# A change to a kernel

A Trainium2 kernel in Tile. Each change is traced through the code before it is run; then its result is given, and at the end why.

## The inputs

From the reference program:

~~~python
D_MODEL = 1024
BATCH = 1
SEQ = 256
DEPTH = 2
GRID_W = 64
CTX_LEN = 256
Q_BLOCK = 128
ROPE_BASE = 10000.0
EPS = 1e-6
MLA_HEADS = 8
MLA_NOPE = 64
MLA_ROPE = 32
MLA_QK = MLA_NOPE + MLA_ROPE
MLA_V = 64
MLA_Q_RANK = 384
MLA_KV_RANK = 256
GQA_HEADS = 8
GQA_KV_HEADS = 2
GQA_GROUP = GQA_HEADS // GQA_KV_HEADS
GQA_DIM = 64
FOUR_GROUPS = 4
FOUR_GROUP_DIM = 128
FOUR_WIDTH = FOUR_GROUPS * FOUR_GROUP_DIM
D_FF = 2816
CONV_W = 3
N_BRANCH = 3
KV_COLS = MLA_KV_RANK + MLA_ROPE + 2 * GQA_KV_HEADS * GQA_DIM
Q_COLS = MLA_Q_RANK + GQA_HEADS * GQA_DIM
FOUR_START = KV_COLS + Q_COLS
GATE_START = FOUR_START + FOUR_WIDTH
IN_COLS = GATE_START + N_BRANCH * D_MODEL
N_MIXERS = 3
D_HEAD = 64
ROT_DIM = D_HEAD // 4
ROPE_THETA = 500000.0
PLE_DIM = 256
RMS_EPS = 1e-6
NEG_INF = -1e30
N_NORMS = 8
A_PAIRS = ((128, 1), (512, 4), (2048, 16))
A_HEADS = 8
A_BLOCK = 64
B_HEADS = 16
B_KV_HEADS = 4
B_RADIUS = 128
B_BLOCK = 128
C_HEADS = 16
NA_ROWS = 8
NA_COLS = 16
NA_QC = 16
def setup_inputs(seed=0):
    out = dict(first_inputs(seed))
    for name, value in second_inputs(seed + 1).items():
        if name != "x":
            out[name + "_2"] = value
    return out
def setup_inputs(seed=0):
    import zlib
    import numpy as np
    out = dict(_drawn_inputs(seed))
    spreads = {}
    factors = {'g_norm1': 8.0,
     'g_norm2': 5.304,
     'g_cq': 8.0,
     'g_ckv': 8.0,
     'g_qn_mla': 8.0,
     'g_kn_mla': 8.0,
     'g_qn_gqa': 8.0,
     'g_kn_gqa': 8.0,
     'conv_b': 6.952,
     'b_sink_2': 8.0,
     'norm_g_2': 8.0}
    for name, (base, spread) in spreads.items():
        noise = np.random.default_rng([zlib.crc32(name.encode()), seed]).standard_normal(out[name].shape)
        drawn = base * np.exp(spread * noise) if base else spread * noise
        out[name] = __import__('jax').numpy.asarray(drawn.astype(out[name].dtype))
    for name, factor in factors.items():
        out[name] = (out[name] * factor).astype(out[name].dtype)
    return out
~~~

## The kernel

This version passes the check below. Parts that the changes do not touch are left out, as marked.

~~~python
from contextlib import ExitStack
import numpy as np
import concourse.bass as bass
import concourse.tile as tile
from concourse import mybir
from concourse._compat import with_exitstack
F32 = mybir.dt.float32
F32R = mybir.dt.float32r
ACTF = mybir.ActivationFunctionType
ALU = mybir.AluOpType
AXX = mybir.AxisListType.X
PSUM = bass.MemoryType.PSUM
D = 1024
KD = 8
SEQ = 256
DFF = 2816
FT = 22
EPS = 1e-6
KV_COLS = 544
GQ0 = 928
FOUR0 = 1440
GATE0 = 1952
CH = 1024
MARK = None
def mk(nc, label):
    if MARK is not None:
        MARK.append((label, nc.get_next_instruction_name()))
def f32(ap):
    return ap.bitcast(F32)
@with_exitstack
def block_kernel(ctx: ExitStack, tc: tile.TileContext, a: dict, out: bass.AP, dump=None):
    nc = tc.nc
    act, dve, pool, pe = nc.scalar, nc.vector, nc.gpsimd, nc.tensor
    const = ctx.enter_context(tc.tile_pool(name="const", bufs=1))
    wraw = ctx.enter_context(tc.tile_pool(name="wraw", bufs=4))
    wsp = ctx.enter_context(tc.tile_pool(name="wsp", bufs=4))
    b1 = ExitStack()
    st = ctx.enter_context(tc.tile_pool(name="st", bufs=6))
    macc = b1.enter_context(tc.tile_pool(name="macc", bufs=1))
    xtp = b1.enter_context(tc.tile_pool(name="xtp", bufs=1))
    pmm = ctx.enter_context(tc.tile_pool(name="pmm", bufs=6, space=PSUM))
    ptp = ctx.enter_context(tc.tile_pool(name="ptp", bufs=2, space=PSUM))
    def mmt():
        return pmm.tile([128, 512], F32, tag="mm", name="mm")
    def tpt():
        return ptp.tile([128, 512], F32, tag="tp", name="tp")
    axt, mdt = mmt, mmt
    def stat(n=1):
        return st.tile([128, n], F32, tag=f"s{n}", name=f"s{n}")
    ident = const.tile([128, 128], F32, name="ident")
    nc.sync.dma_start(out=ident, in_=a["k_ident"])
    ones = const.tile([128, 128], F32, name="ones")
    dve.memset(ones, 1.0)
    mhalf = const.tile([128, 16], F32, name="mhalf")
    dve.memset(mhalf, -0.5)
    def rows_to_cols(name, srcs):
        n = sum(s.shape[0] for s in srcs)
        r = wraw.tile([128, CH], F32, tag="raw", name="raw")
        at = 0
        for s in srcs:
            nc.sync.dma_start(out=r[at:at + s.shape[0], :128], in_=s)
            at += s.shape[0]
        return n, r
    def cols_from(name, n, r):
        p = tpt()
        pe.transpose(p[:, :n], r[:n, :128], ident[:n, :n])
        c = const.tile([128, n], F32, name=name)
        dve.tensor_copy(c, p[:, :n])
        return c
    def r128(ap):
        return ap.rearrange("a (k p) -> (a k) p", p=128)
# ... lines 72 to 74 left out
    def split(hdst, ldst, src):
        act.copy(hdst, src)
        dve.tensor_tensor(ldst, src, f32(hdst), op=ALU.subtract)
    wsps = [wsp]
    def load(w, k0, nk, c0, n):
        raw = wraw.tile([128, CH], F32, tag="raw", name="raw")
# ... lines 81 to 86 left out
        h = wp.tile([128, CH], F32R, tag="wh", name="wh")
        lo = wp.tile([128, CH], F32R, tag="wl", name="wl")
# ... lines 89 to 92 left out
    def mm3(o, lhs, rhs, start, stop):
        pe.matmul(o, lhs[0], rhs[0], start=start, stop=False)
        pe.matmul(o, lhs[0], rhs[1], start=False, stop=False)
        pe.matmul(o, lhs[1], rhs[0], start=False, stop=stop)
    def rstd_of(ssq, n, mult, eps, dst=None):
        r = stat(n) if dst is None else dst
        pool.tensor_scalar(r, ssq, mult, eps, op0=ALU.mult, op1=ALU.add)
        pool.tensor_tensor(r, r, mhalf[:, :n], op=ALU.pow)
        return r
    def tok_rstd(src, junk):
        q = stat()
        act.activation(junk, src, ACTF.Square, accum_out=q)
        return rstd_of(q, 1, 1.0 / D, EPS)
    def to_xT_plain(xn, dst, j):
        for half in range(2):
            p = tpt()
            pv = p.rearrange("p (k c) -> p k c", k=4)
            for k in range(4):
                kk = half * 4 + k
                pe.transpose(pv[:, k, :], xn[:, kk * 128:(kk + 1) * 128], ident)
            sl = (slice(None), slice(half * 4, half * 4 + 4), slice(j * 128, j * 128 + 128))
            act.copy(dst[0][sl], pv)
            dve.tensor_tensor(dst[1][sl], pv, f32(dst[0][sl]), op=ALU.subtract)
    def norm_row(wk, src, g, dst, j):
        xn = wk.tile([128, D], F32, tag="xn", name="xn")
        rs = tok_rstd(src, xn)
        dve.scalar_tensor_tensor(xn, src, rs, g, op0=ALU.mult, op1=ALU.mult)
        to_xT_plain(xn, dst, j)
    def norm_mod(wk, src, A, sh, dst, j):
        xn = wk.tile([128, D], F32, tag="xn", name="xn")
        rs = tok_rstd(src, xn)
        dve.tensor_scalar(xn, src, rs, None, op0=ALU.mult)
        for half in range(2):
            p = tpt()
            pv = p.rearrange("p (k c) -> p k c", k=4)
            xg = wk.tile([128, 4, 128], F32, tag="xg", name="xg")
# ... lines 129 to 138 left out
    xbig = [xtp.tile([128, 2 * KD * SEQ], F32R, name=f"xT{i}") for i in "hl"]
    xslot = [0]
    def new_xT(ng):
        if ng == 2:
            return tuple(b.rearrange("p (k t) -> p k t", k=KD) for b in xbig)
        xslot[0] ^= 1
        at = xslot[0] * KD * SEQ
        return tuple(b[:, at:at + KD * SEQ].rearrange("p (k t) -> p k t", k=KD) for b in xbig)
    def grp(pair, i):
        return tuple(p[:, :, i * SEQ:(i + 1) * SEQ] for p in pair)
    def tk(pair, k, j):
        return (pair[0][:, k, j * 128:j * 128 + 128], pair[1][:, k, j * 128:j * 128 + 128])
    def proj_tok(w, c0, n, xs, kts, evac, pre=()):
        nk = CH // n
        ps = [mmt() for _ in xs]
        for k0 in range(0, kts, nk):
            m = min(nk, kts - k0)
            wp = pre.pop(0) if pre else load(w, k0, m, c0, n)
            for p, (pair, j) in zip(ps, xs):
                for k in range(m):
                    mm3(p[:, :n], tk(pair, k0 + k, j), (wp[0][:, k], wp[1][:, k]),
                        k0 + k == 0, k0 + k == kts - 1)
        for i, p in enumerate(ps):
            evac(i, p)
    def bcast_rows(wk, cols, scale, dst):
        for half in range(2):
            p = tpt()
            for k in range(4):
                dg = wk.tile([128, 128], F32, tag="dg", name="dg")
                dve.tensor_scalar(dg, ident, cols[:, half * 4 + k:half * 4 + k + 1], None, op0=ALU.mult)
                pe.matmul(p[:, k * 128:(k + 1) * 128], ones, dg, start=True, stop=True)
            act.activation(dst[:, half * 512:half * 512 + 512], p, ACTF.Copy, scale=scale)
    mcols = [const.tile([128, 48, 2], F32, name=f"mcols{l}") for l in range(2)]
    def mod_rows(sp, cT32, sel, c):
        ps = mdt()
        for k2 in range(4):
            raw = sp.tile([128, 2, 512], F32, tag="mraw", name="mraw")
# ... lines 176 to 181 left out
        row = sp.tile([128, 512], F32, tag="mrow", name="mrow")
# ... lines 183 to 189 left out
    def mod_step(eng, acc, raw, k, s):
        col = cT[:, s, k:k + 1]
        if k == 0:
            eng.tensor_scalar(acc, raw, col, 0.0, op0=ALU.mult, op1=ALU.add)
        else:
            eng.scalar_tensor_tensor(acc, raw, col, acc, op0=ALU.mult, op1=ALU.add)
    def mod_finish(l, accs, f0, nf):
        ps = mdt()
        for i, (s, acc) in enumerate(accs):
            for f in range(nf):
                pe.matmul(ps[:, i * nf + f:i * nf + f + 1], acc[:, f * 128:(f + 1) * 128], ones[:, 0:1],
                          start=True, stop=True)
        for i, (s, acc) in enumerate(accs):
            dve.tensor_tensor(mcols[l][:, f0:f0 + nf, s], ps[:, i * nf:(i + 1) * nf], bmod[:, l, f0:f0 + nf], op=ALU.add)
    def mod_pieces(l, c, vecs):
        accs = []
        def piece(k2):
            raw = wraw.tile([128, CH], F32, tag="raw", name="raw").rearrange("p (k c) -> p k c", k=2)
            nc.sync.dma_start(out=raw, in_=a["w_mod"][l, k2 * 256:(k2 + 1) * 256, c * 512:(c + 1) * 512].rearrange(
                "(k p) c -> p k c", p=128))
            if k2 == 0:
                accs.extend((s, macc.tile([128, 512], F32, tag=f"acc{s}", name="acc")) for s in vecs)
            for k in range(2):
                for s, acc in accs:
                    mod_step(dve, acc, raw[:, k], 2 * k2 + k, s)
            if k2 == 3:
                mod_finish(l, accs, c * 4, 4)
# ... lines 217 to 219 left out
    def tick():
        bg_rate[1] += 1
        if bg and bg_rate[1] % bg_rate[0] == 0:
            bg.pop(0)()
    def flush():
        while bg:
            bg.pop(0)()
    def mod_scale(l, sc0, gn, s, name):
        A = const.tile([128, 8], F32, name=name)
        dve.scalar_tensor_tensor(A, mcols[l][:, sc0:sc0 + 8, s], 1.0, gn[:, l, :], op0=ALU.add, op1=ALU.mult)
        return A
    def brow(pl, name, src, n, q=pool, **kw):
        t = pl.tile([128, n], F32, name=name, **kw)
        q.dma_start(out=t, in_=src[None, :].to_broadcast([128, n]))
        return t
    def ld(pl, name, src, shape, q=pool):
        t = pl.tile(shape, F32, name=name)
        q.dma_start(out=t, in_=src)
        return t
    def small(kv, l):
# ... lines 240 to 245 left out
        def col(name, srcs):
            t = kv.tile([128, 1], F32, name=name)
            at = 0
            for v in srcs:
                n = v.shape[0]
                nc.sync.dma_start(out=t[at:at + n, :], in_=v[:, None])
                at += n
            return t
# ... lines 254 to 257 left out
        r["cq1"] = kv.tile([128, 1], F32, name="cq1")
# ... lines 259 to 263 left out
        def tab(name, rt, g, half):
            w = 2 * half
            t = kv.tile([128, 2, 2 * w], F32, name=name)
            for z, o, src in ((0, 0, 0), (1, 0, half), (1, half, 0)):
                n = w if z == 0 else half
                sl = (slice(None), slice(None), slice(z * w + o, z * w + o + n))
                pool.tensor_tensor(t[sl], rt[sl], g[:, None, src:src + n].to_broadcast([128, 2, n]), op=ALU.mult)
            return t
# ... lines 272 to 275 left out
    rows0 = at0.enter_context(tc.tile_pool(name="rows0", bufs=1))
    mk(nc, 'mods0a')
    x0 = tuple(b.rearrange("p (k t) -> p k t", k=KD) for b in xbig)
    with tc.tile_pool(name="nrm0", bufs=4) as nw, tc.tile_pool(name="start", bufs=8) as sp:
        cT32 = sp.tile([128, 8, 32], F32, name="cT32", bufs=1)
        dve.memset(cT32, 0.0)
        dve.tensor_copy(cT32[:, :, 0:2], cT.rearrange("p s k -> p k s"))
        sel = sp.tile([128, 32], F32, name="sel", bufs=1)
        dve.tensor_reduce(sel, ident.rearrange("p (q r) -> p r q", q=4), axis=AXX, op=ALU.add)
        xnT = nw.tile([128, KD, 2 * SEQ], F32, name="xnT", bufs=1)
        def tok_in(i):
            s = nw.tile([128, D], F32, tag="xin", name="xin")
            nc.sync.dma_start(out=s, in_=[a["ctx"][0], a["x"][0]][i // 2][(i % 2) * 128:(i % 2) * 128 + 128, :])
            xn = nw.tile([128, D], F32, tag="xn", name="xn", bufs=2)
# ... lines 290 to 308 left out
        A1 = [sp.tile([128, 8], F32, name=f"A1{g}", bufs=1) for g in range(2)]
        def apply(half):
            ks = slice(half * 4, half * 4 + 4)
            for g in range(2):
                dve.scalar_tensor_tensor(A1[g][:, ks], mcols[0][:, 8 + half * 4:12 + half * 4, 1 - g], 1.0, gn1[:, 0, ks],
                                         op0=ALU.add, op1=ALU.mult)
            for k in range(half * 4, half * 4 + 4):
                for g in range(2):
                    sl = (slice(None), k, slice(g * SEQ, g * SEQ + SEQ))
                    xg = sp.tile([128, SEQ], F32, tag="xg", name="xg")
                    act.activation(xg, xnT[sl], ACTF.Identity, scale=A1[g][:, k:k + 1], bias=mcols[0][:, k, 1 - g:2 - g])
                    dve.tensor_copy(x0[0][sl], xg)
                    dve.tensor_tensor(x0[1][sl], xg, f32(x0[0][sl]), op=ALU.subtract)
# ... lines 322 to 333 left out
        apply(1)
    mk(nc, 'consts')
    ctx_res = ExitStack()
    def rope(wk, v, H, half, tab, d0):
        w = 2 * half
        t1 = wk.tile([128, 512], F32, tag="rp", name="rp1")[:, :H * w].rearrange("p (h d) -> p h d", h=H)
        t2 = wk.tile([128, 512], F32, tag="rp", name="rp2")[:, :H * w].rearrange("p (h d) -> p h d", h=H)
        src = v[:, :, d0:d0 + w]
        cc, ss = tab[:, 0:w], tab[:, w:2 * w]
        dve.tensor_tensor(t1, src, cc[:, None, :].to_broadcast([128, H, w]), op=ALU.mult)
        dve.tensor_tensor(t2[:, :, :half], v[:, :, d0 + half:d0 + w],
                          ss[:, None, :half].to_broadcast([128, H, half]), op=ALU.mult)
        dve.tensor_tensor(t2[:, :, half:], v[:, :, d0:d0 + half],
                          ss[:, None, half:].to_broadcast([128, H, half]), op=ALU.mult)
        dve.tensor_tensor(src, t1, t2, op=ALU.add)
    def power(dst, src, add, n):
        pool.tensor_scalar(dst, src, 1.0, add, op0=ALU.mult, op1=ALU.add)
        pool.tensor_tensor(dst, dst, mhalf[:, :n], op=ALU.pow)
    flip = [0]
    def evac_any(dst, src, scale=None):
        flip[0] ^= 1
        if flip[0]:
            if scale is None:
                act.copy(dst, src)
            else:
                act.activation(dst, src, ACTF.Copy, scale=scale)
        elif scale is None:
            dve.tensor_copy(dst, src)
        else:
            dve.tensor_scalar(dst, src, scale, None, op0=ALU.mult)
    def transposed(dst_of, blocks, rows, scale=None):
        for i0 in range(0, len(blocks), 4):
            n = min(4, len(blocks) - i0)
            p = tpt()
            pv = p.rearrange("p (k c) -> p k c", k=4)
            for i in range(n):
                pe.transpose(pv[:rows, i, :], blocks[i0 + i], ident)
            evac_any(dst_of(i0, n), pv[:rows, :n, :], scale)
    def pipe(units):
        live = []
        for u in units:
            for g in list(live):
                if next(g, "end") == "end":
                    live.remove(g)
            next(u)
            live.append(u)
            yield
        while live:
            for g in list(live):
                if next(g, "end") == "end":
                    live.remove(g)
            yield
    def pipe_new(units):
        live = []
        for u in units:
            next(u)
            for g in list(live):
                if next(g, "end") == "end":
                    live.remove(g)
            live.append(u)
            yield
        for g in live:
            for _ in g:
                yield
    def attn_units(wk, npr, nk, q_of, k_of, v_of, r_of, dst_of):
        def unit(pr, qt, pts):
            heads = (2 * pr, 2 * pr + 1)
            n = nk * 128
            ss = []
            for h in heads:
                s = mmt()
                pe.matmul(s[:, :n], q_of(h, qt), k_of(h), start=True, stop=True)
                ss.append(s)
            yield
            ps = []
            for h, s in zip(heads, ss):
                nm = stat()
                dve.tensor_reduce(nm, s[:, :n], axis=AXX, op=ALU.max, negate=True)
                dve.tensor_tensor(nm, nm, r_of(h, qt), op=ALU.mult)
                p = wk.tile([128, 768], F32, tag="p", name="p")
                sm = stat()
                act.activation(p[:, :n], s[:, :n], ACTF.Exp, scale=r_of(h, qt), bias=nm, accum_out=sm)
                ps.append((p, sm))
            yield
            if qt == 0:
                pts.extend(wk.tile([128, 4, SEQ], F32, tag="t6", name="pt") for _ in heads)
            for e, (p, sm) in enumerate(ps):
                rc = stat()
                dve.reciprocal(rc, sm)
                dve.tensor_scalar(p[:, :n], p[:, :n], rc, None, op0=ALU.mult)
                transposed(lambda i0, m: pts[e][:, i0:i0 + m, qt * 128:qt * 128 + 128],
                           [p[:, i * 128:(i + 1) * 128] for i in range(nk)], 128)
            if qt == 1:
                yield
                av = axt()
                for kt in range(nk):
                    for e, h in enumerate(heads):
                        pe.matmul(av[e * 64:(e + 1) * 64, :SEQ], v_of(h, kt), pts[e][:, kt, :],
                                  start=kt == 0, stop=kt == nk - 1)
                evac_any(dst_of(pr), av[:, :SEQ])
        out = []
        for pr in range(npr):
            pts = []
            out += [unit(pr, qt, pts) for qt in range(2)]
        return out
    def layer(l, res, qgroups):
        ng = len(qgroups)
        w_in = a["w_in"][l]
        src_in = [a["ctx"][0], a["x"][0]]
        xA = new_xT(2)
        xT = [grp(xA, 0), grp(xA, 1)]
        xq = tuple(p[:, :, qgroups[0] * SEQ:] for p in xA)
        T = ng * SEQ
        at, sm = (at0, small0) if l == 0 else (ExitStack(), None)
        if l == 1:
            mk(nc, f'norm1 l{l}')
            sm = small(at.enter_context(tc.tile_pool(name=f"rows{l}", bufs=1)), l)
            with tc.tile_pool(name=f"nrm{l}", bufs=2) as nw:
                for g in range(2):
                    A = mod_scale(l, 8, gn1, 1 - g, f"A1{l}{g}")
# ... lines 454 to 457 left out
        with ExitStack() as es:
            oes = ExitStack()
            osk = oes.enter_context(tc.tile_pool(name=f"osk{l}", bufs=1, side="right"))
            oT = [{g: osk.tile([128, 4, SEQ], F32, name=f"oT{b}{g}") for g in qgroups} for b in range(3)]
            with at:
                wk = at.enter_context(tc.tile_pool(name=f"atw{l}", bufs=2))
                wp4 = at.enter_context(tc.tile_pool(name=f"atw4{l}", bufs=4))
                kv = at.enter_context(tc.tile_pool(name=f"kv{l}", bufs=1))
                class WK:
                    def tile(self, shape, dt, tag, name):
                        return (wp4 if tag in ("t6", "p") else wk).tile(shape, dt, tag=tag, name=name)
                wq = WK()
                toks = [(g, j) for g in range(2) for j in range(2)]
                qtoks = [(g, j) for g in qgroups for j in range(2)]
                nq = len(qtoks)
                dft_d = sm["dft_d"]
                def lhs(ts):
                    return [(xT[g], j) for g, j in ts]
                kT = kv.tile([128, 8, 512], F32, name="kT")
                vM = kv.tile([128, 4, 8, 64], F32, name="vM")
                qT = {}
                kTg = kv.tile([128, 2, 512], F32, name="kTg")
                vG = kv.tile([128, 4, 128], F32, name="vG")
                qTg = {g: kv.tile([128, 4, SEQ], F32, name=f"qTg{g}") for g in qgroups}
                rcK = kv.tile([128, 4], F32, name="rcK")
                rcQ = kv.tile([128, 4], F32, name="rcQ")
                qkr = kv.tile([128, 4], F32, name="qkr")
                krg = kv.tile([128, 4, 32], F32, name="krg")
                rqM = kv.tile([128, 4, 8], F32, name="rqM")
                rqG = kv.tile([128, 4, 8], F32, name="rqG")
                def latent(p, n, grow, rc, dst, j):
                    xn = wq.tile([128, 768], F32, tag="p", name="lat")
                    q = stat()
                    dve.tensor_tensor(xn[:, :n], p[:, :n], grow, op=ALU.mult)
                    act.activation(xn[:, 384:384 + n], p[:, :n], ACTF.Square, accum_out=q)
                    rstd_of(q, 1, 1.0 / n, EPS, dst=rc)
                    t = tpt()
                    tv = t.rearrange("p (k c) -> p k c", k=4)
                    m = n // 128
                    for k in range(m):
                        pe.transpose(tv[:, k, :], xn[:, k * 128:(k + 1) * 128], ident)
                    sl = (slice(None), slice(0, m), slice(j * 128, j * 128 + 128))
                    act.copy(dst[0][sl], tv[:, :m, :])
                    dve.tensor_tensor(dst[1][sl], tv[:, :m, :], f32(dst[0][sl]), op=ALU.subtract)
                def latent_pair(name):
                    t = wq.tile([128, 2, 3, SEQ], F32R, tag="t6", name=name)
                    return t[:, 0], t[:, 1]
                cT_ = {g: latent_pair("ckv") for g in range(2)}
                def ev_ckv(i, p):
                    g, j = toks[i]
                    kr = krg[:, i:i + 1, :]
                    junk = st.tile([128, 32], F32, tag="j32", name="junk", bufs=2)
                    act.activation(junk, p[:, 256:288], ACTF.Square, accum_out=qkr[:, i:i + 1])
                    dve.tensor_tensor(kr[:, 0], p[:, 256:288], sm["gkr"], op=ALU.mult)
                    latent(p, 256, sm["g_ckv"], rcK[:, i:i + 1], cT_[g], j)
                    if g == 1:
                        rope(wq, kr, 1, 16, sm["rk"][:, j], 0)
# ... lines 515 to 517 left out
                def ev_cq(i, p):
                    g, j = qtoks[i]
                    latent(p, 384, sm["g_cq"], rcQ[:, i:i + 1], qT_[g], j)
# ... lines 521 to 524 left out
                def ev_kvg(i, p):
# ... lines 526 to 528 left out
                    t = wq.tile([128, 768], F32, tag="p", name="kng")
# ... lines 530 to 548 left out
                for i, (g, j) in enumerate(toks):
# ... lines 550 to 555 left out
                    kn = wq.tile([128, 768], F32, tag="p", name="kn").rearrange("p (h d) -> p h d", h=8)
                    sq = wq.tile([128, 768], F32, tag="p", name="sq")[:, :512].rearrange("p (h d) -> p h d", h=8)
# ... lines 558 to 573 left out
                    transposed(lambda i0, n: kT[:96, i0:i0 + n, i * 128:i * 128 + 128],
                               [kn[:, h, :] for h in range(8)], 96, sm["ck"][:96])
                def ev_qg(i, p):
                    g, j = qtoks[i]
                    qr = wq.tile([128, 768], F32, tag="p", name="qr")[:, :512]
                    act.copy(qr.rearrange("p (i b d) -> p b i d", b=2, d=64), p.rearrange("p (b i d) -> p b i d", b=2, d=64))
                    sq = wq.tile([128, 768], F32, tag="p", name="sq")[:, :512]
                    act.activation(sq, p, ACTF.Square)
                    r = rqG[:, i, :]
                    dve.tensor_reduce(r, sq.rearrange("p (h d) -> p h d", h=8), axis=AXX, op=ALU.add)
                    power(r, r, 64 * EPS, 8)
                    if g == 1:
                        rope(wq, qr.rearrange("p (h d) -> p h d", h=8), 8, 32, sm["rgq"][:, j], 0)
                    transposed(lambda i0, n: qTg[g][:, i0:i0 + n, j * 128:j * 128 + 128],
                               [qr[:, z * 128:z * 128 + 128] for z in range(4)], 128, sm["cg0"] if g == 0 else None)
                mk(nc, 'w_in qg')
                proj_tok(w_in, GQ0, 512, lhs(qtoks), KD, ev_qg)
                def up_q(g):
                    qT[g] = kv.tile([128, 8, SEQ], F32, tag="qT", name="qT")
                    pool.memset(qT[g][96:], 0.0)
                    w_q = [load(a["w_uq"][l], 0, 3, c0, 256) for c0 in (0, 256, 512)]
                    for j in range(2):
                        i = qtoks.index((g, j))
                        ps = [mmt(), mmt()]
                        for c in range(3):
                            for k in range(3):
                                mm3(ps[c // 2][:, (c % 2) * 256:(c % 2) * 256 + 256], tk(qT_[g], k, j),
                                    (w_q[c][0][:, k], w_q[c][1][:, k]), k == 0, k == 2)
                        qn = wq.tile([128, 768], F32, tag="p", name="qn")
                        act.copy(qn[:, :512], ps[0])
                        act.copy(qn[:, 512:], ps[1][:, :256])
                        sq = wq.tile([128, 768], F32, tag="p", name="sq")
                        rc = rcQ[:, i:i + 1]
                        act.activation(sq, qn, ACTF.Square, scale=rc)
                        qv = qn.rearrange("p (h d) -> p h d", h=8)
                        r = rqM[:, i, :]
                        dve.tensor_reduce(r, sq.rearrange("p (h d) -> p h d", h=8), axis=AXX, op=ALU.add)
                        power(r, r, 96 * EPS, 8)
                        pool.tensor_scalar(r, r, rc, 0.0, op0=ALU.mult, op1=ALU.add)
                        if g == 1:
                            rope(wq, qv, 8, 16, sm["rq"][:, j], 64)
                        transposed(lambda i0, n: qT[g][:96, i0:i0 + n, j * 128:j * 128 + 128],
                                   [qv[:, h, :] for h in range(8)], 96, (sm["cq1"] if g == 1 else sm["cq0"])[:96])
                mk(nc, 'uq')
                up_q(qgroups[0])
                fx = {}
                def ev_four(i, p):
                    g, j = qtoks[i]
                    if j == 0:
                        fx[g] = wq.tile([128, 2, 512], F32, tag="t6", name="fx")
                    evac_any(fx[g][:, j, :], p)
                mk(nc, 'w_in four')
                proj_tok(w_in, FOUR0, 512, lhs(qtoks), KD, ev_four)
                mk(nc, 'dft')
                dft_l = wq.tile([128, 2, 512], F32, tag="t6", name="dft_l")
                pool.dma_start(out=dft_l, in_=a["k_dft_l"])
                def dft(g, c):
                    p = mmt()
                    for j in range(2):
                        pe.matmul(p, fx[g][:, j, c * 128:(c + 1) * 128], dft_l[:, j, :], start=j == 0, stop=j == 1)
                    mid = wq.tile([128, 512], F32, tag="rp", name="mid")
                    evac_any(mid, p)
                    yield
                    p2 = axt()
                    for z in range(2):
                        pe.matmul(p2[:, :SEQ], dft_d[:, z, :], mid[:, z * 256:(z + 1) * 256], start=z == 0, stop=z == 1)
                    evac_any(oT[2][g][:, c, :], p2[:, :SEQ])
                for _ in pipe_new([dft(g, c) for g in qgroups for c in range(4)]):
                    pass
                for g in qgroups:
                    nk = 2 if g == 0 else 4
                    mk(nc, f'attn {g}')
                    def mla(g=g, nk=nk, q=qT[g]):
                        return attn_units(
                            wq, 4, nk,
                            lambda h, qt: q[:, h, qt * 128:qt * 128 + 128],
                            lambda h: kT[:, h, :nk * 128],
                            lambda h, kt: vM[:, kt, h, :],
                            lambda h, qt: rqM[:, qtoks.index((g, qt)), h:h + 1],
                            lambda pr: oT[0][g][:, pr, :])
                    def gqa(g=g, nk=nk, q=qTg[g]):
                        return attn_units(
                            wq, 4, nk,
                            lambda h, qt: q[:, h % 4, qt * 128:qt * 128 + 128],
                            lambda h: kTg[:, h // 4, :nk * 128],
                            lambda h, kt: vG[:, kt, 64 * (h // 4):64 * (h // 4) + 64],
                            lambda h, qt: rqG[:, qtoks.index((g, qt)), h:h + 1],
                            lambda pr: oT[1][g][:, pr, :])
                    if g != qgroups[-1]:
                        for _ in pipe(mla()):
                            pass
                        up_q(qgroups[1])
                        for _ in pipe(gqa()):
                            pass
                    else:
                        for _ in pipe(mla() + gqa()):
                            pass
            if dump:
                for b in range(3):
                    for g in qgroups:
                        dump(f"oT{b}_{l}_{g}", oT[b][g], [128, 4, SEQ])
            if l == 0:
                for c in range(4, 12):
                    bg.extend(mod_pieces(0, c, (0, 1)))
            yp = es.enter_context(tc.tile_pool(name=f"yp{l}", bufs=1))
            mk(nc, 'merge')
            yT = (yp.tile([128, KD, T], F32R, name="yh"), yp.tile([128, KD, T], F32R, name="yl"))
            with ExitStack() as ms:
                ym = ms.enter_context(tc.tile_pool(name=f"ym{l}", bufs=1))
                yw = ms.enter_context(tc.tile_pool(name=f"yw{l}", bufs=2))
                yacc = ym.tile([128, KD, T], F32, name="yacc")
                for b, wb in enumerate(("w_br_mla", "w_br_gqa", "w_four")):
                    op = (yw.tile([128, 4, T], F32R, tag="oh", name="oh"),
                          yw.tile([128, 4, T], F32R, tag="ol", name="ol"))
                    for i, g in enumerate(qgroups):
                        oi = grp(op, i)
                        split(oi[0], oi[1], oT[b][g])
                    for f2 in range(4):
                        gw = [load(w_in, k0, 4, GATE0 + b * D + f2 * 256, 256) for k0 in (0, 4)]
                        gps = [mmt() for _ in range(2)]
                        for e in range(2):
                            for k in range(KD):
# ... lines 696 to 700 left out
                        for e in range(2):
                            ft = f2 * 2 + e
                            th = yw.tile([128, 512], F32, tag="th", name="th")
                            act.activation(th[:, :T], gps[e][:, :T], ACTF.Tanh, scale=0.5)
                            bp = mmt()
                            for k in range(4):
                                mm3(bp[:, :T],
# ... lines 708 to 712 left out
                            else:
                                t2 = yw.tile([128, 512], F32, tag="t2", name="t2")
# ... lines 715 to 719 left out
            oes.close()
            mk(nc, 'w_o')
            if res is None:
                res = new_res()
# ... lines 724 to 726 left out
            gw_ = es.enter_context(tc.tile_pool(name=f"gt{l}", bufs=2))
            gtb = {}
            for g in qgroups:
                gtb[g] = gw_.tile([128, D], F32, tag="gtb", name="gtb")
                bcast_rows(gw_, mcols[l][:, 16:24, 1 - g], 0.5, gtb[g])
            x2 = new_xT(ng)
            xT2 = {g: grp(x2, i) for i, g in enumerate(qgroups)}
            A2 = {g: mod_scale(l, 32, gn2, 1 - g, f"A2{l}{g}") for g in qgroups}
            ys = [(grp(yT, i), j) for i in range(ng) for j in range(2)]
            for hf in range(2):
                def ev_o(i, p):
                    g, j = qtoks[i]
                    t = gw_.tile([128, 512], F32, tag="t5", name="t5")
                    dve.tensor_tensor(t, p, gtb[g][:, hf * 512:hf * 512 + 512], op=ALU.mult)
                    r = res[g][j][:, hf * 512:hf * 512 + 512]
                    dve.tensor_tensor(r, r, t, op=ALU.add)
                    if hf == 1:
                        norm_mod(gw_, res[g][j], A2[g], mcols[l][:, 24:32, 1 - g], xT2[g], j)
                proj_tok(a["w_o"][l], hf * 512, 512, ys, KD, ev_o)
        return res, x2
    def new_res():
        px = ctx.enter_context(tc.tile_pool(name="resx", bufs=1, side="right"))
        pc = ctx_res.enter_context(tc.tile_pool(name="resc", bufs=1, side="right"))
        return [[p.tile([128, D], F32, name=f"res{g}{j}") for j in range(2)] for g, p in enumerate((pc, px))]
    def conv_ffn(l, res, xT, groups):
        ng = len(groups)
        T = ng * SEQ
# ... lines 754 to 756 left out
        with ExitStack() as es:
            gp = es.enter_context(tc.tile_pool(name=f"gT{l}", bufs=1))
            fw = es.enter_context(tc.tile_pool(name=f"fw{l}", bufs=2))
            gh = gp.tile([128, nf, ng, SEQ], F32R, name="gh")
            gl = gp.tile([128, nf, ng, SEQ], F32R, name="gl")
            gtb = {}
            for g in groups:
                gtb[g] = fw.tile([128, D], F32, tag="gtb", name="gtb")
                bcast_rows(fw, mcols[l][:, 40:48, 1 - g], 1.0, gtb[g])
            for f0, f1 in parts:
                for fp in range(f0, f1, 2):
                    u = {}
                    for half in range(2):
                        cw0 = half * DFF + fp * 128
                        wp = [load(a["w_up"][l], k0, 4, cw0, 256) for k0 in (0, 4)]
                        for e in range(2):
# ... lines 773 to 779 left out
                            uc = fw.tile([128, 512], F32, tag=f"u{half}", name="uc")[:, :T]
# ... lines 781 to 787 left out
                    for e in range(2):
# ... lines 789 to 792 left out
                        else:
                            un = fw.tile([128, SEQ], F32, tag="un", name="un")
# ... lines 795 to 826 left out
    def ffn_add(fw, p, r, gtb, hf):
        sl = slice(hf * 512, hf * 512 + 512)
        t = fw.tile([128, 512], F32, tag="t5", name="t5")
        dve.tensor_tensor(t, p, gtb[:, sl], op=ALU.mult)
        dve.tensor_tensor(r[:, sl], r[:, sl], t, op=ALU.add)
# ... lines 832 to 851 left out
    hp = ctx.enter_context(tc.tile_pool(name="hp", bufs=1, side="right"))
    h = [hp.tile([128, D], F32, name=f"h{j}") for j in range(2)]
# ... lines 854 to 860 left out
    wsps.append(ctx.enter_context(tc.tile_pool(name="wsp2", bufs=2)))
    NS = 6
# ... lines 863 to 865 left out
    LEAD = 4
    gp = ctx.enter_context(tc.tile_pool(name="grow", bufs=3))
    w2 = ctx.enter_context(tc.tile_pool(name="w2", bufs=13))
    rg = ctx.enter_context(tc.tile_pool(name="rg", bufs=1))
# ... lines 870 to 873 left out
    def w2t(name, shape=(128, 512), dt=F32):
        n = int(np.prod(shape[1:]))
        t = w2.tile([128, 512], dt, tag="w2", name=name)[:, :n]
        return t if len(shape) == 2 else t.rearrange("p (a b) -> p a b", a=shape[1])
    def use(j, key, *args):
        if j == 0:
            loaded[key] = load(*args)
            return loaded[key]
        return loaded.pop(key)
    def gain(j, i, n):
        if j == 0:
            gains[i, n] = brow(gp, "g", a["norm_g_2"][i, n], D, tag="g")
            return gains[i, n]
        return gains.pop((i, n))
    def halves():
        return [slice(0, 512), slice(512, 1024)]
    def pre_norm(j, i, n):
        g = gain(j, i, n)
        xT = tuple(rg.tile([128, KD, 128], F32R, tag=f"x{p}{j}", name="x") for p in "hl")
# ... lines 893 to 900 left out
        rs = st.tile([128, 1], F32, tag=f"rs{j}", name="rs")
# ... lines 902 to 911 left out
    def post_add(j, ys, g, fac, eps):
        q = stat(2)
        yg = [w2t("yg"), w2t("yg")]
        for hf, sl in enumerate(halves()):
            act.activation(w2t("junk"), ys[hf], ACTF.Square, accum_out=q[:, hf:hf + 1])
            dve.scalar_tensor_tensor(yg[hf], ys[hf], fac, g[:, sl], op0=ALU.mult, op1=ALU.mult)
        r = stat()
        dve.tensor_scalar(r, q[:, 0:1], q[:, 1:2], eps, op0=ALU.add, op1=ALU.add)
        pool.tensor_tensor(r, r, mhalf[:, 0:1], op=ALU.pow)
        for hf, sl in enumerate(halves()):
            dve.scalar_tensor_tensor(h[j][:, sl], yg[hf], r, h[j][:, sl], op0=ALU.mult, op1=ALU.add)
    def t1(pair, k):
        return pair[0][:, k, :], pair[1][:, k, :]
    def cols(j, key, w, kts, c0, n, lhs, p):
        nk = CH // n
        for k0 in range(0, kts, nk):
            m = min(nk, kts - k0)
            wp = use(j, (key, c0, k0), w, k0, m, c0, n)
            for k in range(m):
                mm3(p[:, :n], t1(lhs, k0 + k), (wp[0][:, k], wp[1][:, k]), k0 + k == 0, k0 + k == kts - 1)
            yield
    def rows(j, key, w, kts, lhs, ps):
        for k in range(kts):
            wp = use(j, (key, k), w, k, 1, 0, 1024)
            for hf, sl in enumerate(halves()):
                mm3(ps[hf], t1(lhs, k), (wp[0][:, 0, sl], wp[1][:, 0, sl]), k == 0, k == kts - 1)
            if k < kts - 1:
                yield
    def ffn2(j, i, n):
# ... lines 941 to 944 left out
        for c in range(6):
# ... lines 946 to 949 left out
            if c == 0:
                while j == 0 and i > 0 - n and ("attn", i if n else i - 1) not in seen:
                    yield "wait"
                t = rg.tile([128, 6144], F32R, tag=f"R{j}", name="gT")[:, :2 * FT * 128].rearrange("p (z f c) -> p z f c", z=2, f=FT)
# ... lines 954 to 967 left out
        ps = [mmt(), mmt()]
# ... lines 969 to 971 left out
    def rope16(v, H, j):
        t = [w2t(f"rp{z}")[:, :H * 16].rearrange("p (h d) -> p h d", h=H) for z in range(2)]
        cc, ss = rope2[:, j, 0:16], rope2[:, j, 16:32]
        dve.tensor_tensor(t[0], v[:, :, :16], cc[:, None, :].to_broadcast([128, H, 16]), op=ALU.mult)
        for o in range(2):
            dve.tensor_tensor(t[1][:, :, o * 8:o * 8 + 8], v[:, :, 8 - o * 8:16 - o * 8],
                              ss[:, None, o * 8:o * 8 + 8].to_broadcast([128, H, 8]), op=ALU.mult)
        dve.tensor_tensor(v[:, :, :16], t[0], t[1], op=ALU.add)
    def four_T(t, n, dst):
        p = tpt()
        pv = p.rearrange("p (k c) -> p k c", k=4)
        for k in range(n):
            pe.transpose(pv[:, k, :], t[:, k * 128:(k + 1) * 128], ident)
        evac_any(dst, pv[:, :n])
    RT = {}
    def mixer(j, i):
        A = i == 0
# ... lines 989 to 991 left out
        if j == 0:
            mask = rg.tile([128, 2, 512 if A else SEQ], F32, tag="mask", name="mask")
            pool.dma_start(out=mask, in_=a["k_mask_a" if A else "k_mask_b"])
            RT["mask"] = mask
        nrs = st.tile([128, 1], F32, tag=f"nrs{j}", name="nrs")
        pool.tensor_scalar(nrs, rs, -0.125, 0.0, op0=ALU.mult, op1=ALU.add)
        R = rg.tile([128, 6144], F32, tag=f"R{j}", name="R")
        RT[j] = R
        nkT, nqT = (12, 12) if A else (2, 8)
        def v3(t, at, n):
            return t[:, at:at + n * 128].rearrange("p (k c) -> p k c", k=n)
        def kT(t):
            return v3(t, 0, 2 * nkT).rearrange("p (k b) c -> p k b c", b=2)
        def V(t):
            return t[:, 3072:3072 + (1536 if A else 256)]
        for b in range(2):
            pool.memset(kT(R)[64 * (1 - b):64 * (1 - b) + 64, :, b], 0.0)
        qT = v3(R, 4608, nqT)
        oT = tuple(rg.tile([128, 8, 128], F32R, tag=f"o{p}{j}", name="oT") for p in "hl")
        def q_evac(p, n, c0):
            t = w2t("qk")
            if A:
                act.activation(t[:, :n * 64], p[:, :n * 64], ACTF.Copy, scale=nrs)
            else:
                act.activation(t.rearrange("p (i b d) -> p i b d", b=2, d=64),
                               p.rearrange("p (b i d) -> p i b d", b=2, d=64), ACTF.Copy, scale=nrs)
            rope16(t[:, :n * 64].rearrange("p (h d) -> p h d", h=n), n, j)
            four_T(t, n // 2, qT[:, c0:c0 + n // 2])
        def k_evac(t, n, c0):
            p = tpt()
            pv = p.rearrange("p (k c) -> p k c", k=4)
            for k in range(n):
                pe.transpose(pv[:, k, :], t[:, k * 128:(k + 1) * 128], ident)
            for b in range(2):
                r = slice(64 * b, 64 * b + 64)
                evac_any(kT(R)[r, c0:c0 + n, b], pv[r, :n])
        def qcols(half):
            if A:
                for gi in range(3):
                    p = mmt()
                    yield from cols(j, ("q", i, half, gi), w, KD, gi * 512 + half * 256, 256, xT, p)
                    q_evac(p, 4, gi * 4 + half * 2)
            else:
                p = mmt()
                yield from cols(j, ("q", i, half), w, KD, half * 512, 512, xT, p)
                q_evac(p, 8, half * 4)
# ... lines 1038 to 1061 left out
        def unit(pr):
            heads = (2 * pr, 2 * pr + 1)
            blocks = ((0, 0), (0, 1), (1, j), (2, j)) if A else ((0, 0), (0, 1))
            n = len(blocks) * 128
            ss = []
            for e, hd in enumerate(heads):
                s = mmt()
                for b, (gi, src) in enumerate(blocks):
                    if A:
                        q, k = qT[:, gi * 4 + pr, :], kT(RT[src])[:, gi * 4 + pr, e, :]
                    else:
                        q, k = qT[:, (hd // 8) * 4 + hd % 4, :], kT(RT[src])[:, hd // 8, (hd // 4) % 2, :]
                    pe.matmul(s[:, b * 128:b * 128 + 128], q, k, start=True, stop=True)
                ss.append(s)
            yield
            ps = []
            for s, hd in zip(ss, heads):
                S = w2t("S")
                nm = stat()
                if not A:
                    pool.tensor_copy(S[:, n:n + 1], nsink[:, hd:hd + 1])
                dve.tensor_tensor_reduce(S[:, :n], s[:, :n], RT["mask"][:, j, :], scale=1.0,
                                         scalar=3e38 if A else nsink[:, hd:hd + 1], op0=ALU.add, op1=ALU.min, accum_out=nm)
                sm = stat()
                w = n if A else n + 1
                act.activation(S[:, :w], S[:, :w], ACTF.Exp, scale=-1.0, bias=nm, accum_out=sm)
                ps.append((S, sm))
            yield
            pts = []
            for S, sm in ps:
                rc = stat()
                dve.reciprocal(rc, sm)
                dve.tensor_scalar(S[:, :n], S[:, :n], rc, None, op0=ALU.mult)
                PT = w2t("PT", (128, n // 128, 128))
                four_T(S, n // 128, PT)
                pts.append(PT)
            yield
            av = mmt()
            for b, (gi, src) in enumerate(blocks):
                for e, hd in enumerate(heads):
                    at = gi * 512 + hd * 64 if A else (hd // 4) * 64
                    pe.matmul(av[64 * e:64 * e + 64, :128], V(RT[src])[:, at:at + 64], pts[e][:, b, :],
                              start=b == 0, stop=b == len(blocks) - 1)
            act.copy(oT[0][:, pr, :], av[:, :128])
            dve.tensor_tensor(oT[1][:, pr, :], av[:, :128], f32(oT[0][:, pr, :]), op=ALU.subtract)
# ... lines 1107 to 1109 left out
        for _ in pipe([unit(pr) for pr in range(npr)]):
# ... lines 1111 to 1116 left out
        for _ in pipe([unit(pr) for pr in range(npr, 2 * npr)]):
# ... lines 1118 to 1122 left out
        ps = [mmt(), mmt()]
# ... lines 1124 to 1126 left out
    def tok_rows(ap, j, r):
        return ap.rearrange("(i r) c -> r i c", r=4)[2 * j + r]
    def ple(j, i):
        mk(nc, f'ple {i} t{j}')
        R = rg.tile([128, 6144], F32, tag=f"R{j}", name="Rp")
        pT = tuple(rg.tile([128, 8, 128], F32R, tag=f"o{p}{j}", name="pT") for p in "hl")
# ... lines 1133 to 1146 left out
        hrs = st.tile([128, 1], F32, tag=f"nrs{j}", name="hrs")
# ... lines 1148 to 1157 left out
    def stream(j):
        for i in range(2):
            yield from ffn2(j, i, 0)
            dump_res1(dump, f"h_{i}a", h, j)
            yield from mixer(j, i)
            dump_res1(dump, f"h_{i}b", h, j)
            yield from ffn2(j, i, 1)
            dump_res1(dump, f"h_{i}c", h, j)
            yield from ple(j, i)
            dump_res1(dump, f"h_{i}d", h, j)
        for r in range(2):
            nc.sync.dma_start(out=tok_rows(out[0], j, r), in_=h[j][64 * r:64 * r + 64, :])
# ... lines 1170 to 1181 left out
def dump_res1(dump, name, h, j):
    if dump:
        dump(f"{name}_0_{j}", h[j], [128, D])
def dump_res(dump, name, res):
    if dump:
        for g, r in enumerate(res):
            for j in range(2):
                dump(f"{name}_{g}_{j}", r[j], [128, D])
_INS = ["x", "c", "ctx", "c_ctx", "w_mod", "b_mod", "g_norm1", "g_norm2", "w_in", "g_cq", "g_ckv",
# ... lines 1191 to 1196 left out
    def tiles(m):
        return np.ascontiguousarray(m.reshape(2, 128, *m.shape[1:]).swapaxes(0, 1).astype(f))
    def axial(rot):
        n = rot // 4
        inv = (f(10000.0) ** (-np.arange(n, dtype=f) / f(n))).astype(f)
        row, col = (tok // 64).astype(f), (tok % 64).astype(f)
        ang = np.concatenate([row[:, None] * inv, col[:, None] * inv], axis=-1)
        c, s = np.cos(ang), np.sin(ang)
        return [c, c, -s, s]
# ... lines 1206 to 1229 left out
def kernel(**inputs):
# ... lines 1231 to 1234 left out
    data = {name: np.ascontiguousarray(inputs[name]) for name in _INS}
    data.update(_constants())
    for name, v in data.items():
        arrays[f"in_{name}_dram"] = v
        aps[name] = nc.dram_tensor(f"in_{name}_dram", v.shape, mybir.dt.from_np(v.dtype), kind="ExternalInput").ap()
    out = nc.dram_tensor("out_0_dram", (1, SEQ, D), F32, kind="ExternalOutput").ap()
# ... lines 1241 to 1245 left out
~~~

## The check

Each version is built for the chip and then run in the instruction-level simulator with its race detector on. The run must end, and the outputs must be finite and agree with the reference within bounds. A version can fail by a data race, a semaphore race, a deadlock, NaN or inf, wrong values, a read of memory that it has not written, or a refusal by the build. The simulator fills memory that was never written with NaN and refuses most reads of bytes that still belong to an earlier tile. Tile gives a tile its slot at its first write; tiles of one tag take their slots in the order in which the code first writes them, while other ready work may be reordered; a deadlock over slots is found when the kernel is built.

## Change 1, to the kernel above

~~~diff
--- before.py
+++ after.py
@@ -396,33 +396,52 @@
             for _ in g:
                 yield
     def attn_units(wk, npr, nk, q_of, k_of, v_of, r_of, dst_of):
+        n = nk * 128
+        one = n <= 256
         def unit(pr, qt, pts):
             heads = (2 * pr, 2 * pr + 1)
-            n = nk * 128
-            ss = []
-            for h in heads:
+            if one:
                 s = mmt()
-                pe.matmul(s[:, :n], q_of(h, qt), k_of(h), start=True, stop=True)
-                ss.append(s)
+                ss = [s[:, :n], s[:, n:2 * n]]
+            else:
+                ss = [mmt()[:, :n] for _ in heads]
+            for h, v in zip(heads, ss):
+                pe.matmul(v, q_of(h, qt), k_of(h), start=True, stop=True)
             yield
-            ps = []
-            for h, s in zip(heads, ss):
-                nm = stat()
-                dve.tensor_reduce(nm, s[:, :n], axis=AXX, op=ALU.max, negate=True)
-                dve.tensor_tensor(nm, nm, r_of(h, qt), op=ALU.mult)
+            nm, sm, rc = stat(2), stat(2), stat(2)
+            if one:
+                dve.tensor_reduce(nm, s[:, :2 * n].rearrange("p (e t) -> p e t", e=2), axis=AXX, op=ALU.max, negate=True)
                 p = wk.tile([128, 768], F32, tag="p", name="p")
-                sm = stat()
-                act.activation(p[:, :n], s[:, :n], ACTF.Exp, scale=r_of(h, qt), bias=nm, accum_out=sm)
-                ps.append((p, sm))
+                ps = [p[:, :n], p[:, n:2 * n]]
+            else:
+                ps = [wk.tile([128, 768], F32, tag="p", name="p")[:, :n] for _ in heads]
+                for e in range(2):
+                    dve.tensor_reduce(nm[:, e:e + 1], ss[e], axis=AXX, op=ALU.max, negate=True)
+            dve.tensor_tensor(nm, nm, r_of(heads[0], qt), op=ALU.mult)
+            for e in range(2):
+                act.activation(ps[e], ss[e], ACTF.Exp, scale=r_of(heads[0], qt)[:, e:e + 1], bias=nm[:, e:e + 1],
+                               accum_out=sm[:, e:e + 1])
             yield
+            dve.reciprocal(rc, sm)
+            for e in range(2):
+                dve.tensor_scalar(ps[e], ps[e], rc[:, e:e + 1], None, op0=ALU.mult)
+            if one:
+                yield
             if qt == 0:
-                pts.extend(wk.tile([128, 4, SEQ], F32, tag="t6", name="pt") for _ in heads)
-            for e, (p, sm) in enumerate(ps):
-                rc = stat()
-                dve.reciprocal(rc, sm)
-                dve.tensor_scalar(p[:, :n], p[:, :n], rc, None, op0=ALU.mult)
-                transposed(lambda i0, m: pts[e][:, i0:i0 + m, qt * 128:qt * 128 + 128],
-                           [p[:, i * 128:(i + 1) * 128] for i in range(nk)], 128)
+                if one:
+                    t = wk.tile([128, 2, 2, SEQ], F32, tag="t6", name="pt")
+                    pts.extend([t[:, 0], t[:, 1]])
+                    pts.append(t)
+                else:
+                    pts.extend(wk.tile([128, 4, SEQ], F32, tag="t6", name="pt") for _ in heads)
+            qs = slice(qt * 128, qt * 128 + 128)
+            if one:
+                transposed(lambda i0, m: pts[2][:, :, :, qs].rearrange("p e k t -> p (e k) t"),
+                           [p[:, i * 128:(i + 1) * 128] for i in range(4)], 128)
+            else:
+                for e in range(2):
+                    transposed(lambda i0, m: pts[e][:, i0:i0 + m, qs],
+                               [ps[e][:, i * 128:(i + 1) * 128] for i in range(nk)], 128)
             if qt == 1:
                 yield
                 av = axt()
@@ -431,11 +450,10 @@
                         pe.matmul(av[e * 64:(e + 1) * 64, :SEQ], v_of(h, kt), pts[e][:, kt, :],
                                   start=kt == 0, stop=kt == nk - 1)
                 evac_any(dst_of(pr), av[:, :SEQ])
-        out = []
         for pr in range(npr):
             pts = []
-            out += [unit(pr, qt, pts) for qt in range(2)]
-        return out
+            for qt in range(2):
+                yield unit(pr, qt, pts)
     def layer(l, res, qgroups):
         ng = len(qgroups)
         w_in = a["w_in"][l]
@@ -640,34 +658,29 @@
                     evac_any(oT[2][g][:, c, :], p2[:, :SEQ])
                 for _ in pipe_new([dft(g, c) for g in qgroups for c in range(4)]):
                     pass
-                for g in qgroups:
-                    nk = 2 if g == 0 else 4
-                    mk(nc, f'attn {g}')
-                    def mla(g=g, nk=nk, q=qT[g]):
-                        return attn_units(
+                mk(nc, 'attn')
+                def units():
+                    for g in qgroups:
+                        nk = 2 if g == 0 else 4
+                        qm, qg = qT[g], qTg[g]
+                        yield from attn_units(
                             wq, 4, nk,
-                            lambda h, qt: q[:, h, qt * 128:qt * 128 + 128],
-                            lambda h: kT[:, h, :nk * 128],
+                            lambda h, qt, qm=qm: qm[:, h, qt * 128:qt * 128 + 128],
+                            lambda h, nk=nk: kT[:, h, :nk * 128],
                             lambda h, kt: vM[:, kt, h, :],
-                            lambda h, qt: rqM[:, qtoks.index((g, qt)), h:h + 1],
-                            lambda pr: oT[0][g][:, pr, :])
-                    def gqa(g=g, nk=nk, q=qTg[g]):
-                        return attn_units(
+                            lambda h, qt, g=g: rqM[:, qtoks.index((g, qt)), h:h + 2],
+                            lambda pr, g=g: oT[0][g][:, pr, :])
+                        if g != qgroups[-1]:
+                            up_q(qgroups[1])
+                        yield from attn_units(
                             wq, 4, nk,
-                            lambda h, qt: q[:, h % 4, qt * 128:qt * 128 + 128],
-                            lambda h: kTg[:, h // 4, :nk * 128],
+                            lambda h, qt, qg=qg: qg[:, h % 4, qt * 128:qt * 128 + 128],
+                            lambda h, nk=nk: kTg[:, h // 4, :nk * 128],
                             lambda h, kt: vG[:, kt, 64 * (h // 4):64 * (h // 4) + 64],
-                            lambda h, qt: rqG[:, qtoks.index((g, qt)), h:h + 1],
-                            lambda pr: oT[1][g][:, pr, :])
-                    if g != qgroups[-1]:
-                        for _ in pipe(mla()):
-                            pass
-                        up_q(qgroups[1])
-                        for _ in pipe(gqa()):
-                            pass
-                    else:
-                        for _ in pipe(mla() + gqa()):
-                            pass
+                            lambda h, qt, g=g: rqG[:, qtoks.index((g, qt)), h:h + 2],
+                            lambda pr, g=g: oT[1][g][:, pr, :])
+                for _ in pipe(units()):
+                    pass
             if dump:
                 for b in range(3):
                     for g in qgroups:
~~~

### Trace

1. The diff in order.
 - `attn_units`, head: `n` and `one = n <= 256` are set once per call.
 - Stage 1: with `one`, a single "mm" bank holds both heads' scores at columns 0:256 and 256:512. Otherwise there are two banks, as before.
 - Stage 2: `nm`, `sm`, `rc` become `stat(2)` (tag "s2", 6 slots). One "p" tile per unit when `one`, two otherwise. `r_of` now returns two columns.
 - Stage 3: the reciprocal and scaling, then an extra `yield` when `one`.
 - Transposes: with `one`, one "t6" tile [128, 2, 2, 256] per pair, with `pts[2]` the whole tile. Otherwise unchanged.
 - `attn_units` becomes a generator of units.
 - `layer`: one generator `units()` feeds a single `pipe`. `up_q(qgroups[1])` runs inside it, while units are live.

2. Stage 1, banks. For g=0, nk=2 and n=256, so `s[:, n:2 * n]` is 256:512, and 512 fp32 is exactly one 2 KiB bank. Both matmuls use `start=True`. Does the second destroy the first? The Trainium skill's PSUM page says `first_mm` clears bits over the bank and not data. Each group here is one matmul, so nothing accumulates afterwards; head 0's columns keep their values. For g=1, n=512, so `one` is false and each head keeps its own bank.

3. Stage 2, shapes. `s[:, :2 * n].rearrange("p (e t) -> p e t", e=2)` is [128, 2, 256], and reducing X gives [128, 2], the shape of `nm`. The multiply uses `rqM[:, i, h:h + 2]` with h = 2pr: columns 0:2, 2:4, up to 6:8. The old code used column h for head h, so column e matches head 2pr+e. The activations take `[:, e:e + 1]` for scale, bias and `accum_out`, all [128, 1]. `post_add` already accumulates into columns of a `stat(2)` in this form. Both `nm` columns are written before the tensor_tensor in either branch: one reduce with `one`, otherwise two reduces over `nm[:, e:e + 1]`.

4. Stat slots. All three are created together, but slots come at first write: `nm` and `sm` in stage 2, `rc` in stage 3. `nm` ends at the exps, `sm` at the reciprocal, `rc` at the scaling. `pipe` advances older units first, so at steady state one `sm` waits while an `rc` and a new `nm`, `sm` are written: four or fewer of six. Tag "s2" already exists in `st`, so no space is added.

5. Transposes with `one`. Blocks are `p[:, i * 128:...]` for i=0..3, in order head 0 kt 0, kt 1, head 1 kt 0, kt 1. The destination `pts[2][:, :, :, qs].rearrange("p e k t -> p (e k) t")` has e step 512 and k step 256; 512 = 2·256, so the merge is one step of 256 with count 4. `transposed` makes one pass (4 blocks), so ignoring `i0` in the lambda is harmless. The AV matmul reads `pts[e][:, kt, :]` from `t[:, e]`, where block 2e+kt landed. `qs` covers 0:128 for qt=0 and 128:256 for qt=1, so all 256 columns are written before AV. With `one`, p columns 0:512 are all written by the exps before any read.

6. Order inside a pair. Unit qt=0 fills `pts` at its stage 4, and qt=1 reaches its stage 4 one `pipe` trip later. For u0 and u1 those are the trips of u3 and u4. `pts` exists in time.

7. Closures. Is any lambda bound late across g? `qm`, `qg`, `nk` and `g` are defaults where they are used; `vM` and `vG` do not depend on g. `n` and `one` belong to each `attn_units` frame, `pr`, `qt`, `pts` are arguments of `unit`. For g=1, `qm = qT[1]` is read after `up_q(1)` ran in the g=0 trip. In layer 1, if only g=1 is in `qgroups`, `qT[qgroups[0]]` was made earlier and no second `up_q` runs.

8. `up_q` among live units. It runs when `pipe` asks for the ninth unit. State then: u7 stage 1 done, u6 stage 2, u5 stage 3, u4 finished, u3 finished with its AV. Tag "qT" has one slot: `pool.memset(qT[g][96:], 0.0)` must wait for readers of the old tile. Those are the stage 1 matmuls of u0..u7, all already issued in code; GQA uses `qTg`. No later reader of the old tile exists.

9. "p" slots at that point (4). u5 and u6 hold one each, and their transposes come after `up_q` in code. `up_q` writes qn, sq for j=0, then qn, sq for j=1. Two slots are free for the first pair. Can the second pair be stuck on u5? `sq` is released after its tensor_reduce and `qn` after its transposes; neither needs u5 or u6. The scheduler allocates from a free pool, so j=1 takes the slots j=0 gives back. Were slots instead handed out in strict rotation, j=1 would want u5's slot, whose transposes are behind j=1's in tag "tp", a cycle. The free pool is what removes it. u7's p follows after these, with slots freed again.

10. Other tags there. "mm" (6): u7's scores hold one and `up_q` uses two per j, five in all even without release. "tp" (2): no transposed block is outstanding, since u4's evacuation is already issued. "t6" (4): `qT_[1]` is presumably one of the latent pairs (its creation is left out) and is held until `up_q`; pair 2's tile is the other, and AV of pair 2 comes later. g=0 now needs one t6 tile per pair where it took two, so the pressure drops. `rqM` rows written are i=2,3 and the live units read i=0,1.

11. The seam from g=0 GQA to g=1 MLA. Call the first g=1 units v0, v1. On v1's trip: u14 transposes and frees its p, u15 scales, v0 writes two p: three of four. On v2's trip: u15 frees, v0's transposes free two, v1 takes two. For t6: the last g=0 pair holds one until u15's AV on v3's trip, v0 takes two on v2's trip: three of four. v2 takes two on v4's trip, after v1's AV, which the older-first order traces before it. For "mm": v0 scores two, an AV one, next scores two: at most five.

12. Drain. After the generator ends, `while live` steps every remaining unit to its end before `with at` closes, so each `oT[0]` and `oT[1]` column block is written by `evac_any(dst_of(pr), av[:, :SEQ])`. Engines and memories: VectorE instructions read one PSUM tensor at most, GpSimd touches only SBUF here, so no operand rule is newly strained.

13. Weighing. No fault followed to the end. The riskiest new access is `up_q` taking "p" and "qT" slots while u5 to u7 are unfinished. It closes because all old `qT` reads are already issued and because `qn` and `sq` release without any later unit, with slots taken from the free pool. The next risk, the merged `(e k)` view, closes on 512 = 2·256. The forecast is a pass.

Verdict before the run: it passes the check (chance of passing: 85 in 100).

### Result

The version passed the check.

## Why change 1 passed

A near version read memory that it had not written, or went out of bounds:

~~~text
RuntimeError: Attempt to read data for sbuf tensor oT10_432 (id: 96) accessed memory that's potentially conflicting with
  - xg_397 (line 318, id: 87)
~~~

From that version to this one:

~~~diff
--- before.py
+++ after.py
@@ -426,5 +426,6 @@
             for e in range(2):
                 dve.tensor_scalar(ps[e], ps[e], rc[:, e:e + 1], None, op0=ALU.mult)
-            yield
+            if one:
+                yield
             if qt == 0:
                 if one:
@@ -665,18 +666,18 @@
                         yield from attn_units(
                             wq, 4, nk,
-                            lambda h, qt: qm[:, h, qt * 128:qt * 128 + 128],
-                            lambda h: kT[:, h, :nk * 128],
+                            lambda h, qt, qm=qm: qm[:, h, qt * 128:qt * 128 + 128],
+                            lambda h, nk=nk: kT[:, h, :nk * 128],
                             lambda h, kt: vM[:, kt, h, :],
-                            lambda h, qt: rqM[:, qtoks.index((g, qt)), h:h + 2],
-                            lambda pr: oT[0][g][:, pr, :])
+                            lambda h, qt, g=g: rqM[:, qtoks.index((g, qt)), h:h + 2],
+                            lambda pr, g=g: oT[0][g][:, pr, :])
                         if g != qgroups[-1]:
                             up_q(qgroups[1])
                         yield from attn_units(
                             wq, 4, nk,
-                            lambda h, qt: qg[:, h % 4, qt * 128:qt * 128 + 128],
-                            lambda h: kTg[:, h // 4, :nk * 128],
+                            lambda h, qt, qg=qg: qg[:, h % 4, qt * 128:qt * 128 + 128],
+                            lambda h, nk=nk: kTg[:, h // 4, :nk * 128],
                             lambda h, kt: vG[:, kt, 64 * (h // 4):64 * (h // 4) + 64],
-                            lambda h, qt: rqG[:, qtoks.index((g, qt)), h:h + 2],
-                            lambda pr: oT[1][g][:, pr, :])
+                            lambda h, qt, g=g: rqG[:, qtoks.index((g, qt)), h:h + 2],
+                            lambda pr, g=g: oT[1][g][:, pr, :])
                 for _ in pipe(units()):
                     pass
~~~

The break point is the seam between groups. `pipe` pulls the next unit before it advances older ones, so with one generator over both groups, `g` is already 1 while g=0 units are unfinished. By Python's rule, a lambda reads an enclosing variable when it is called.

Counting trips from 0, units 8 to 15 are the g=0 GQA units, and trip 16 pulls the first g=1 unit. A g=0 pair writes its output four trips after its qt=1 unit is pulled: trip 17 for unit 13, trip 19 for unit 15. With `lambda pr: oT[1][g][:, pr, :]`, both would write to `oT[1][1]`, leaving `oT[1][0]` columns 2 and 3 unwritten. That matches the near run's refusal on `oT10` (b=1, g=0), whose bytes still belonged to `xg`. The reader is likely `split(oi[0], oi[1], oT[b][g])`; the message does not name it.

`lambda pr, g=g: oT[1][g][:, pr, :]` fixes the group when the lambda is made. The `g=g` on `r_of` likewise protects unit 15's stage 2 on trip 16 (not run separately). `q_of` and `k_of` are called only in stage 1, in the trip that pulls the unit, so late binding does not hurt them.

The old kernel drained its `pipe` per group and used `def gqa(g=g, ...)`.

On a chip. No chip run of this version is shown, and a pass in the simulator leaves that open.

The trace in hindsight. Step 7 decided it: it asked whether any lambda is "bound late across g" and closed on the defaults. It did not walk the seam for `dst_of`, and step 13 ranked `up_q` as riskiest instead. The recounted trips agree: `pts` at the trips of u3 and u4, five "mm" banks at `up_q`, three of four "p" and "t6" slots at the seam, and e step 512 = 2·256. Step 9 rests on how slots are handed back, and step 10's "presumably" rests on left-out lines; the pass settles that the build accepts `up_q` there.

To carry over. When separate drained pipelines are merged into one generator that keeps units alive across a loop variable's change, check each lambda called in a later stage, above all the one choosing the output tile, for binding by default argument.
